# A change to a kernel

A Trainium2 kernel in Tile. Each change is traced through the code before it is run; then its result is given, and at the end why.

## The inputs

From the reference program:

~~~python
D_MODEL = 2048
BATCH = 1
SEQ = 128
DEPTH = 2
DEC_BATCH = 1
DEC_SEQ = 128
PAST_LEN = 128
GRID_W = 64
HEAD_DIM = 128
MLA_HEADS = D_MODEL // (2 * HEAD_DIM)
MLA_Q_LORA = 3 * D_MODEL // 8
MLA_KV_LORA = D_MODEL // 4
MLA_NOPE_DIM = 128
MLA_ROPE_DIM = 64
MLA_V_DIM = 128
GQA_HEADS = D_MODEL // (2 * HEAD_DIM)
GQA_KV_HEADS = 2
DIFF_HEADS = D_MODEL // (2 * HEAD_DIM)
D_FF = ((8 * D_MODEL // 3 + 255) // 256) * 256
CONV_W = 3
ROPE_BASE = 10000.0
EPS = 1e-6
Q_BLOCK = 128
N_EVEN = (DEPTH + 1) // 2
N_ODD = DEPTH // 2
N_IN_AB = MLA_Q_LORA + MLA_KV_LORA + MLA_ROPE_DIM + (GQA_HEADS + 2 * GQA_KV_HEADS) * HEAD_DIM
N_IN_C = DIFF_HEADS * (2 * HEAD_DIM + 2 * HEAD_DIM + 2 * HEAD_DIM)
MLA_SCALE = (MLA_NOPE_DIM + MLA_ROPE_DIM) ** -0.5
HEAD_SCALE = HEAD_DIM ** -0.5
kernel_name = "hybrid_mla_gqa_diffattn_convffn_prefix_dit_step"
~~~

The reference program's inputs, by name, type and shape:

~~~text
x_prompt: float32 [1, 128, 2048]
x_sample: float32 [1, 128, 2048]
cache_mla_ckv: float32 [1, 1, 128, 512]
cache_mla_krope: float32 [1, 1, 128, 64]
cache_gqa_k: float32 [1, 1, 128, 2, 128]
cache_gqa_v: float32 [1, 1, 128, 2, 128]
cache_diff_k: float32 [1, 1, 128, 8, 2, 128]
cache_diff_v: float32 [1, 1, 128, 8, 256]
c: float32 [1, 2048]
c_ctx: float32 [2048]
w_ada: float32 [2, 2048, 12288]
b_ada: float32 [2, 12288]
g_norm_mix: float32 [2, 2048]
g_norm_ffn: float32 [2, 2048]
w_in_ab: float32 [1, 2048, 2880]
g_mla_q: float32 [1, 768]
w_mla_q_up: float32 [1, 768, 1536]
g_mla_kv: float32 [1, 512]
w_mla_kv_up: float32 [1, 512, 2048]
g_gqa_q: float32 [1, 128]
g_gqa_k: float32 [1, 128]
w_out_ab: float32 [1, 2048, 2048]
w_in_c: float32 [1, 2048, 6144]
lambda_q1: float32 [1, 128]
lambda_k1: float32 [1, 128]
lambda_q2: float32 [1, 128]
lambda_k2: float32 [1, 128]
g_diff_sub: float32 [1, 256]
w_out_c: float32 [1, 2048, 2048]
w_ffn_up: float32 [2, 2048, 11264]
w_ffn_conv: float32 [2, 3, 11264]
b_ffn_conv: float32 [2, 11264]
w_ffn_down: float32 [2, 5632, 2048]
g_final: float32 [2048]
~~~

## The kernel

This version passes the check below. Parts that the changes do not touch are left out, as marked.

~~~python
# ... lines 1 to 5 stand in the diff
from concourse import mybir
from concourse._compat import with_exitstack
F32 = mybir.dt.float32
F32R = mybir.dt.float32r
BF16 = mybir.dt.bfloat16
AF = mybir.ActivationFunctionType
ALU = mybir.AluOpType
AX = mybir.AxisListType
PSUM = bass.MemoryType.PSUM
P = 128
D = 2048
KD = D // P
T = 128
# ... lines 19 to 21 left out
NL = 2
# ... lines 23 to 27 left out
NFF = D_FF // P
# ... lines 29 to 32 left out
_FIELDS = [
    ("ident", 128), ("ones", 128), ("inv", 5), ("mhalf", 16),
# ... lines 35 to 40 left out
_AT = {}
# ... lines 42 to 54 left out
LAST_LATE = ([(c, k) for c in range(3) for k in range(8)] + [(c, k) for c in range(3) for k in range(8, 14)]
# ... lines 56 to 63 left out
FEATS += [(1, j, q) for j in (1, 0) for q in range(4)]
FEATS += [(1, 2, 0)]
FEATS += [(1, j, q) for j in (4, 3) for q in range(4)]
FEATS += [(1, 5, 1), (1, 5, 2), (1, 5, 3)]
# ... lines 68 to 77 stand in the diff
    small = ctx.enter_context(tc.tile_pool(name="small", bufs=4))
    pacc = ctx.enter_context(tc.tile_pool(name="pacc", bufs=3, space=PSUM))
# ... lines 80 to 93 stand in the diff
    def C(name):
        a, w = _AT[name]
        return cst[:, a:a + w]
    ident, ones = C("ident"), C("ones")
# ... lines 98 to 102 left out
    scl = T_(keep, [P, NL, 2, KD, 2], "scl")
    condw = T_(keep, [P, KD, 32], "condw")
    pool.memset(condw, 0.0)
    act.activation(condw[:, :, 0:2], C("cond").rearrange("p (k r) -> p k r", r=2), AF.Silu)
# ... lines 107 to 113 stand in the diff
            if next(g, chains) is chains:
                chains.remove(g)
    def start(g):
        if next(g, chains) is not chains:
            chains.append(g)
    def flush():
        while chains:
# ... lines 121 to 123 left out
    def stat_add(st, src, n):
# ... lines 125 to 133 left out
        else:
            pool.tensor_tensor(out=st["acc"], in0=st["acc"], in1=sq, op=ALU.add)
    def rstd(cols, n):
        v = T_(small, [P, 2], "rv")
        at = 0
        for ps in cols:
            w = n // len(cols)
            dve.tensor_scalar(out=v[:, at:at + w], in0=ps, scalar1=EPS, scalar2=None, op0=ALU.add)
            at += w
# ... lines 143 to 147 left out
    def att_bank():
        return T_(ppool["att"], [P, 512], "att", bufs=3)
    def stat_rstd(st, width, bank=bank):
        ps = bank()
# ... lines 152 to 156 left out
    def diagonal(r, cols):
        dg = T_(tmp, [P, 2 * T], "diag", bufs=1)
        for i, c in enumerate(cols):
# ... lines 160 to 162 left out
    def spread(dg, cols=(0, 1), bank=bank):
        ps = bank()
        n = len(cols) * T
        pe.matmul(ps[:, :n], ones, dg[:, :n], start=True, stop=True)
        return ps[:, :n]
    def split(out_hi, out_lo, src, pin=lambda i: i):
        pin(act.copy(out_hi, src))
        pin(dve.tensor_tensor(out=out_lo, in0=src, in1=out_hi.bitcast(F32), op=ALU.subtract))
    fine = [False]
    class Weights:
        def __init__(self, src, nblk, per_tile, cycle=0):
            self.src, self.nblk, self.per = src, nblk, per_tile
            self.cycle = cycle
            self.at, self.blocks = 0, []
            self.half = None
        def load(self):
            raw = T_(wpool, [P, 4, 512], "raw").rearrange("p g n -> p (g n)")
            sp.dma_start(out=raw, in_=self.src[self.at])
            self.at += 1
            return raw
        def ahead(self, pin):
            if not self.half:
                self.half = [self.load(), 0]
            raw, lo = self.half
            self.blocks += self.halves(raw, lo, pin)
            self.half = None if lo else [raw, 8]
        def halves(self, raw, lo, pin=lambda i: i):
            wh = T_(wpool, [P, 1024], "wh", F32R, bufs=4)
            wl = T_(wpool, [P, 1024], "wl", F32R, bufs=4)
            split(wh, wl, raw[:, lo * P:(lo + 8) * P], pin)
            return [(wh[:, b * P:(b + 1) * P], wl[:, b * P:(b + 1) * P]) for b in range(8)]
        def chunk(self):
            while len(self.blocks) < self.nblk:
# ... lines 196 to 199 left out
                if self.cycle:
                    n = min(n, self.cycle - self.at * n % (-(-self.cycle // n) * n))
                n *= self.nblk if self.per < TB else 1
                raw = T_(wpool, [P, 4, 512], "raw").rearrange("p g n -> p (g n)")
                sp.dma_start(out=raw[:, :n * P], in_=self.src[self.at, :, :n * P])
                self.at += 1
                n0 = FINE if fine[0] else 8
                for lo in range(0, n, n0):
                    hi = min(lo + n0, n)
                    w = (hi - lo) * P
                    if lo % 8 == 0:
                        wh_ = T_(wpool, [P, 1024], "wh", F32R, bufs=4)
                        wl_ = T_(wpool, [P, 1024], "wl", F32R, bufs=4)
                    at = lo % 8 * P
                    wh, wl = wh_[:, at:at + w], wl_[:, at:at + w]
                    split(wh, wl, raw[:, lo * P:hi * P])
                    for b in range(hi - lo):
                        s = slice(b * P, (b + 1) * P)
                        self.blocks.append((wh[:, s], wl[:, s]))
# ... lines 219 to 225 stand in the diff
        count = [0] * 3
        for n, (c, k) in enumerate(order):
            if mid and n == len(order) // 2:
                mid()
# ... lines 230 to 232 left out
            a, b = count[c] == 0, count[c] == KD - 1
            count[c] += 1
            pin(pe.matmul(ps[c][:, :NT], wh, xh(k), start=a, stop=False))
            pin(pe.matmul(ps[c][:, :NT], wh, xl(k), start=False, stop=False))
# ... lines 237 to 243 stand in the diff
            k = (i + first) % (last + 1)
            wh, wl = blocks[k]
            fixed(pe.matmul(ps[:, :n], wh, xh(k), start=(i == 0), stop=False))
            fixed(pe.matmul(ps[:, :n], wh, xl(k), start=False, stop=False))
            if between and i == (last + 1) // 2:
                between()
            fixed(pe.matmul(ps[:, :n], wl, xh(k), start=False, stop=(i == last)))
        return ps[:, :n]
    ada = {"i": 2, "t": 0, "due": 0.0}
    feat = {"i": 0, "unit": None, "due": 0.0}
    stage = ["ab"]
    pinned = [False]
    done = set()
    later = []
    def row_tile(l, j, q, t, odd="draw"):
        src = A["w_ada"][l, j, q, t]
        if t % 2 == 0 or odd != "draw":
            raw = T_(wpool, [P, 4, 512], "raw") if odd == "raw" and t % 2 else T_(wpool, [P, 4, 512], "araw", bufs=1)
            sp.dma_start(out=raw, in_=src)
            return [raw[:, g] for g in range(4)]
        out = []
        for h in range(2):
            raw = T_(wpool, [P, 2, 512], "draw", bufs=2)
            sp.dma_start(out=raw, in_=src[:, 2 * h:2 * h + 2])
            out += [raw[:, g] for g in range(2)]
        return out
    def load_half(j, h, raws):
        out = []
        for t in (0, 1):
            if raws:
                raw = T_(wpool, [P, 4, 512], "raw")
                sp.dma_start(out=raw, in_=A["w_ada"][0, j, 0, 2 * h + t])
# ... lines 276 to 280 left out
    def half_unit(j, h, raws, pin=lambda i: i):
        ps = T_(ppool["ada"], [P, 512], "ada", bufs=1)
        for k in range(KD):
            g = k % 4
            pin(pe.matmul(ps[32 * g:32 * g + 32, :NT], condw[:, k, :], raws[k],
                          start=(k < 4), stop=(k >= KD - 4), skip_group_check=True))
        am = T_(tmp, [P, 512], "am", bufs=1)
        act.copy(am[:, :NT], ps[:, :NT])
        pt = T_(ppool["ada"], [P, 512], "ada", bufs=1)
        for b in range(2):
            pe.transpose(pt[:, b * P:(b + 1) * P], am[:, b * P:(b + 1) * P], ident)
        at = slice(2 * h, 2 * h + 2)
        out = mod[:, 0, j, at]
        dve.tensor_reduce(out=out, in_=pt[:, :NT].rearrange("p (b g r) -> p b r g", b=2, g=4)[:, :, 0:2],
                          axis=AX.X, op=ALU.add)
        dve.tensor_tensor(out=out, in0=out, in1=vector("bada", 0, j, 0)[:, at], op=ALU.add)
        if j == 1:
            dve.scalar_tensor_tensor(out=scl[:, 0, 0, at], in0=out, scalar=1.0,
                                     in1=vector("gmix", 0, 0, 0)[:, at], op0=ALU.add, op1=ALU.mult)
        if h == 1:
            done.add((0, j, 0))
    def vector(name, l, j, q):
        at = (l * _AT[name][1] // NL) + j * KD + 4 * q
        return C(name)[:, at:at + 4, None].to_broadcast([P, 4, 2])
    def ada_finish(l, j, q):
        got = dict(ada)
# ... lines 307 to 310 left out
        def turn(pin=None):
            pt = bank() if pin else T_(ppool["ada"], [P, 512], "ada", bufs=1)
            pin = pin or (lambda i: i)
            for b in range(4):
                pin(pe.transpose(pt[:, b * P:(b + 1) * P], got["am"][:, b * P:(b + 1) * P], ident))
            out = mod[:, l, j, 4 * q:4 * q + 4]
            dve.tensor_reduce(out=out, in_=pt.rearrange("p (b g r) -> p b r g", b=4, g=4)[:, :, 0:2],
                              axis=AX.X, op=ALU.add)
            biased(l, j, q)
        return [copy, turn]
    def biased(l, j, q):
        out = mod[:, l, j, 4 * q:4 * q + 4]
        dve.tensor_tensor(out=out, in0=out, in1=vector("bada", l, j, q), op=ALU.add)
        scales(l, j, q, out)
    def scales(l, j, q, out):
        if j in (1, 4):
            dve.scalar_tensor_tensor(out=scl[:, l, j // 4, 4 * q:4 * q + 4], in0=out, scalar=1.0,
                                     in1=vector("gmix" if j == 1 else "gffn", l, 0, q),
# ... lines 329 to 337 stand in the diff
            out = mod[:, l, j, 4 * q + t]
            halves = [(0, 4)] if whole and t % 2 == 0 else [(0, 2), (2, 2)]
            part = T_(small, [P, 2], "part") if len(halves) > 1 else None
            for g, n in halves:
                raw = T_(wpool, [P, 4, 512], "araw", bufs=1) if n == 4 else T_(wpool, [P, 2, 512], "draw", bufs=2)
                sp.dma_start(out=raw, in_=A["w_ada"][l, j, q, t][:, g:g + n])
                for c in range(2):
                    if whole:
# ... lines 346 to 352 stand in the diff
                        accum_out=out[:, c:c + 1] if g + n == 4 else part[:, c:c + 1]))
                    if (t, g + n, c) == (3, 4, 1):
                        scales(l, j, q, mod[:, l, j, 4 * q:4 * q + 4])
                    yield n / 4
    def feature_step():
        if feat["unit"] is None:
            feat["unit"] = feature_unit(*FEATS[feat["i"]], stage[0][:3] == "ffn")
        cost = next(feat["unit"])
        if FEATS[feat["i"]] in done:
            feat["i"] += 1
            feat["unit"] = None
        return cost
    def sum_rows(t, raw, ps=None):
        if t == 0:
            ada["ps"] = ps or T_(ppool["ada"], [P, 512], "ada", bufs=1)
        for g in range(4):
# ... lines 369 to 375 stand in the diff
        if ada["i"] >= until:
            return
        l, j, q = ROWS[ada["i"]]
        t, g = divmod(ada["t"], 4)
        if g == 0:
            ada["raw"] = row_tile(l, j, q, t, "raw" if ada["i"] < 4 else "draw" if ada["i"] < 8 else "araw")
        if g == 3:
            sum_rows(t, ada["raw"])
        ada["t"] += 1
        if ada["t"] == 16:
            later.extend(ada_finish(l, j, q))
            ada["i"] += 1
            ada["t"] = 0
    def pump(rows, feats=0.0, until=None):
        until = until or RLIMIT[stage[0]]
        step()
        ada["due"] += rows
        while ada["due"] >= 0.25:
            if ada["i"] >= until and not later:
                ada["due"] = 0.0
                break
            ada["due"] -= 0.25
            row_step(until)
        feat["due"] += feats
        while feat["due"] >= 0.5 and feat["i"] < FLIMIT[stage[0]]:
            feat["due"] -= feature_step()
    def ensure(l, j, qs=range(4)):
        for u in [(l, j, q) for q in qs]:
            while u in ROWS and ada["i"] <= ROWS.index(u):
                row_step()
            while u in FEATS and u not in done:
                feature_step()
            while u not in done:
                later.pop(0)()
# ... lines 410 to 416 stand in the diff
            pin(eng.tensor_tensor(out=hx[:, c, NT:2 * NT], in0=h, in1=hx[:, c, :NT].bitcast(F32),
                                  op=ALU.subtract))
        for c in chunks:
            h = T_(tmp, [P, NT], "nt", bufs=4)
            pin(dve.tensor_tensor(out=h, in0=x[:, c], in1=rb, op=ALU.mult))
            for g in range(2):
# ... lines 423 to 425 left out
                if g == 0:
                    pin(dve.tensor_scalar(out=h[:, s], in0=h[:, s], scalar1=a_, scalar2=b_,
                                          op0=ALU.mult, op1=ALU.add))
                else:
                    pin(act.activation(h[:, s], h[:, s], AF.Identity, scale=a_, bias=b_))
            pin(act.copy(hx[:, c, :NT], h))
            lows.append((c, h))
            if not fixed or len(lows) > 1:
                low(*lows.pop(0))
        for c, h in lows:
            low(c, h)
    def modulated(st, l, which, W, fixed):
        ensure(l, 3 * which + 1)
        ensure(l, 3 * which)
        while later:
            later.pop(0)()
        u = ROWS[ada["i"]]
# ... lines 443 to 450 left out
        modulate(hx, rb, l, which, range(KD), fixed)
        ada["i"] += 1
        rest = ada_finish(*u)
        def last_rows():
# ... lines 455 to 461 stand in the diff
            W.ahead(lambda i: i)
        return hx, ps, [last_rows, turn]
    def residual(ps, l, which, c, st=None):
        for g in range(2):
            s = slice(g * T, (g + 1) * T)
            dve.scalar_tensor_tensor(out=x[:, c, s], in0=ps[:, s],
                                     scalar=mod[:, l, 3 * which + 2, c, g:g + 1],
                                     in1=x[:, c, s], op0=ALU.mult, op1=ALU.add)
        if st is not None:
            stat_add(st, x[:, c], KD)
    def rope(dst, src, heads, half, cn, sn):
# ... lines 473 to 475 left out
        for a in range(0, P, 2 * half):
            lo, hi = slice(a, a + half), slice(a + half, a + 2 * half)
            for to, of in ((hi, lo), (lo, hi)):
# ... lines 479 to 481 left out
        dve.tensor_tensor(out=dst, in0=dst, in1=t[:, :heads], op=ALU.add)
    def softmax_parts(s, mx, sums, rs, const, p):
# ... lines 484 to 486 left out
        if rs is None:
# ... lines 488 to 491 left out
        for g, c in ((0, slice(0, T)), (1, slice(T, 3 * T))):
            act.activation(p[:, c], s[:, c], AF.Exp, bias=nmx[:, g:g + 1],
                           scale=const if rs is None else rs[:, g:g + 1],
                           accum_out=sums[:, g:g + 1])
    def transposed(pl, p):
        pt = T_(ppool["att"], [P, 512], "att", bufs=3)
        for b in range(3):
            pe.transpose(pt[:, b * T:(b + 1) * T], p[:, b * T:(b + 1) * T], ident)
        o = T_(pl, [P, 3 * T], "pT", bufs=2)
        act.copy(o, pt[:, :3 * T])
        return o
    def head_ab(pl, pairs, rs, v, hx, c):
        s = T_(ppool["att"], [P, 512], "att", bufs=3)
        for g, ks in ((0, slice(0, T)), (1, slice(T, 3 * T))):
            for i, (q, k) in enumerate(pairs):
# ... lines 507 to 510 left out
        p = T_(pl, [P, 3 * T], "p", bufs=2)
# ... lines 512 to 516 left out
        yield
        pT = transposed(pl, p)
        yield
        o = T_(ppool["att"], [P, 512], "att", bufs=3)
        pe.matmul(o[:, 0:T], v(0), pT[:, 0:T], start=True, stop=True)
        pe.matmul(o[:, T:NT], v(1), pT[:, T:2 * T], start=True, stop=False)
        pe.matmul(o[:, T:NT], v(2), pT[:, 2 * T:], start=False, stop=True)
# ... lines 524 to 531 stand in the diff
                kr = T_(ab, [P, 3 * T], "kr")
# ... lines 533 to 543 stand in the diff
                rsm = T_(ab, [P, 2], "rsmla")
                pr = T_(pj, [P, 15, NT], "proj")
                ck, kb, vb = pr[:, 6:10], pr[:, 11:13], pr[:, 13:15]
                sq, sk = stat_init(), stat_init()
                def queries(c):
# ... lines 549 to 554 left out
                    if c == 5:
                        yield
                        yield
# ... lines 558 to 560 left out
                def latents(c):
                    stat_add(sk, ck[:, c], 4)
                    if c == 3:
                        yield
                        yield
                        r = stat_rstd(sk, 512)
                        yield
                        dg = diagonal(r, (0, 1))
                        yield
                        rb = spread(dg)
                        for i in range(4):
# ... lines 572 to 574 left out
                            for g, to in ((0, slice(0, T)), (1, slice(2 * T, 3 * T))):
                                split(kv_in[:, i, 0, to], kv_in[:, i, 1, to],
                                      ck[:, i, g * T:(g + 1) * T])
                        sp.dma_start(out=A["o_ckv"], in_=ck[:, :, 0:T])
                def key_rope():
                    act.copy(kr[:, 0:T], pr[:, 10, 0:T])
                    sp.dma_start(out=A["o_krope"], in_=kr[0:64, 0:T])
                    rope(kr[:, None, 2 * T:], pr[:, 10:11, T:], 1, 32, "rcm", "rsm")
                    yield
                def keys(c):
                    s2 = T_(tmp, [P, NT], "sq", bufs=2)
                    act.activation(s2, kb[:, c], AF.Square)
                    yield
# ... lines 588 to 592 left out
                    yield
                    dg = diagonal(r, (0, 1))
                    yield
                    dve.scalar_tensor_tensor(out=kb[:, c], in0=kb[:, c], scalar=C("gkn"),
                                             in1=spread(dg), op0=ALU.mult, op1=ALU.mult)
                    act.copy(kg[:, c, 0:T], kb[:, c, 0:T])
# ... lines 599 to 601 left out
                def values(c):
                    pt = T_(ppool["att"], [P, 512], "att", bufs=3)
                    for g in range(2):
                        pe.transpose(pt[:, g * T:(g + 1) * T], vb[:, c, g * T:(g + 1) * T], ident)
                    act.copy(vg[:, 0, c], pt[:, 0:T])
                    act.copy(vg[:, 2, c], pt[:, T:NT])
                    if c == 1:
                        sp.dma_start(out=A["o_gqa_v"], in_=vg[:, 0])
                    yield
                def finish(c):
                    if c < 6:
                        start(queries(c))
                    elif c < 10:
                        start(latents(c - 6))
                    elif c == 10:
                        start(key_rope())
                    elif c < 13:
                        start(keys(c - 11))
                    elif c == 14:
                        start(values(0))
                    elif c == 15:
                        start(values(1))
                def part(W, k0, n, first, rate, between=None, **kw):
                    for c in range(23):
                        ps = gemm(W.chunk(), lambda k: hx[:, k0 + k, :NT], lambda k: hx[:, k0 + k, NT:2 * NT])
                        to = pr[:, c] if c < 15 else qb[:, c - 15]
                        if first:
                            act.copy(to, ps)
                        else:
                            dve.tensor_tensor(out=to, in0=to, in1=ps, op=ALU.add)
                        if between:
                            between(c)
                        pump(rate, **kw)
                second = {}
                def second_half(c):
                    if c == 2:
                        second[1] = load_half(1, 1, False)
                    elif c == 8:
                        half_unit(1, 1, second[1])
                        second[0] = load_half(0, 1, False)
                    elif c == 15:
                        half_unit(0, 1, second[0])
                    elif c > 15:
                        pump(2 * RATE["in"], until=4)
                for h in range(2):
                    modulate(hx, rb0, 0, 0, range(2 * h, 2 * h + 2))
                    W = Weights(A["w_in_ab"][3 * h:3 * h + 3], 2, 8, cycle=23)
# ... lines 649 to 652 left out
                W = Weights(A["w_in_ab"][6:], 4, 4, cycle=23)
                for q in range(1, 4):
# ... lines 655 to 658 left out
                        caches()
                        load_row()
                    modulate(hx, rb0, 0, 0, range(4 * q, 4 * q + 4))
                    if q < 3:
# ... lines 663 to 669 stand in the diff
                WK = Weights(A["w_kv_up"], 4, 4)
                qh, qlo = (lambda k: ql[:, k, :NT]), (lambda k: ql[:, k, NT:])
                kh, klo = (lambda k: kv_in[:, k, 0]), (lambda k: kv_in[:, k, 1])
                qn, qr = {}, None
                def gqa_query(h):
# ... lines 675 to 677 left out
                    yield
# ... lines 679 to 686 left out
                def gqa(h):
                    k = kg[:, h // 4]
                    return head_ab(hp, [(qb[:, h], k)], rsb[:, h], lambda b: vg[:, b, h // 4], o, 8 + h)
                def mla(h, qnh, qrh, knh, vh):
                    half = slice(64 * (h % 2), 64 * (h % 2) + 64)
                    return head_ab(hp, [(qnh, knh), (qrh[half], kr[half])], rsm,
# ... lines 693 to 695 left out
                for h in range(8):
                    if h % 2 == 0:
                        for i in range(2):
                            ps = gemm(WQ.chunk(), qh, qlo)
                            qn[h + i] = T_(hp, [P, NT], "qn", bufs=4)
# ... lines 701 to 705 left out
                        qr = T_(hp, [P, NT], "qr", bufs=2)
# ... lines 707 to 713 left out
                    kn = T_(hp, [P, 3 * T], "kn", bufs=2)
# ... lines 715 to 717 left out
                    vt = T_(hp, [P, 3 * T], "vt", bufs=2)
                    act.copy(vt, ps)
                    pump(RATE["heads"], FRATE["heads"])
                    def values_and_head(h, vt, *a):
                        pt = T_(ppool["att"], [P, 512], "att", bufs=3)
                        for b in range(3):
                            pe.transpose(pt[:, b * T:(b + 1) * T], vt[:, b * T:(b + 1) * T], ident)
                        vm = T_(hp, [P, 3, P], "vm", bufs=2)
                        act.copy(vm.rearrange("p b d -> p (b d)"), pt[:, :3 * T])
                        yield
                        yield from mla(h, *a, vm)
# ... lines 729 to 731 left out
        W = Weights(A["w_out_ab"], KD, 1)
        oh, ol = (lambda k: o[:, k, :NT]), (lambda k: o[:, k, NT:2 * NT])
        for c in range(KD):
            fine[0] = c >= KD - QUIET[1]
            residual(gemm(W.chunk(), oh, ol, first=8), l, 0, c, st)
            quiet = c >= KD - QUIET[1]
            pump(0 if quiet else RATE["out0"], 0 if quiet else FRATE["out0"])
    def mixer_c(cp, hx, W, ready, todo, st):
        l = 1
        lm = T_(cp, [P, 2], "lm")
# ... lines 742 to 748 stand in the diff
        dve.scalar_tensor_tensor(out=nlam, in0=ex[:, 1:2], scalar=-LAMBDA_INIT, in1=ex[:, 0:1],
                                 op0=ALU.add, op1=ALU.subtract)
        xh, xl = (lambda k: hx[:, k, :NT]), (lambda k: hx[:, k, NT:2 * NT])
        product = lambda: ready.pop(0) if ready else gemm(W.chunk(), xh, xl, between=todo.pop(0) if todo else None)
        T_(cp, [P, SHIFT // 4 - 24], "pad")
        o_all = T_(cp, [P, KD, ROW], "oall", F32R)
        def project(h):
            q = T_(cp, [P, 2, NT], "dq", bufs=2)
            k = T_(cp, [P, 2, 3 * T], "dk", bufs=2)
            v = T_(cp, [P, 3, 2 * P], "dv", bufs=2)
            sp.dma_start(out=k[:, :, T:2 * T], in_=A["cache_diff_k"][:, 2 * h:2 * h + 2])
            sp.dma_start(out=v[:, 1], in_=A["cache_diff_v"][:, h])
# ... lines 761 to 763 left out
            for dst, to in ((q, T), (k, 2 * T)):
                for i in range(2):
                    ev = T_(cp, [P, NT], "dev", bufs=2)
# ... lines 767 to 770 left out
            sp.dma_start(out=A["o_diff_k"][:, 2 * h:2 * h + 2], in_=k[:, :, 0:T])
            pt = T_(ppool["att"], [P, 512], "att", bufs=3)
            for i in range(2):
                ev = T_(cp, [P, NT], "dev", bufs=2)
# ... lines 775 to 781 left out
            sp.dma_start(out=A["o_diff_v"][:, h], in_=v[:, 0])
            return q, k, v
        def attend(h, q, k, v):
            mx = T_(small, [P, 2, 2], "dmx")
            sums = T_(small, [P, 2, 2], "dsums")
            pj = []
            for j in range(2):
                s = T_(ppool["att"], [P, 512], "att", bufs=3)
# ... lines 790 to 792 left out
                p = T_(cp, [P, 3 * T], f"p{j}", bufs=1)
                softmax_parts(s, mx[:, j], sums[:, j], None, HEAD_SCALE, p)
                pj.append(p)
# ... lines 796 to 799 left out
            for g, ks in ((0, slice(0, T)), (1, slice(T, 3 * T))):
                dve.tensor_scalar(out=pj[1][:, ks], in0=pj[1][:, ks], scalar1=nl[:, g:g + 1],
                                  scalar2=None, op0=ALU.mult)
                dve.scalar_tensor_tensor(out=pj[0][:, ks], in0=pj[0][:, ks],
                                         scalar=rec[:, 0, g:g + 1], in1=pj[1][:, ks],
                                         op0=ALU.mult, op1=ALU.add)
            yield
            pT = transposed(cp, pj[0])
            yield
            o = T_(ppool["att"], [P, 512], "att", bufs=3)
# ... lines 810 to 813 left out
            on = T_(cp, [P, 2, NT], "on", bufs=1)
# ... lines 815 to 818 left out
            pool.tensor_scalar(out=var, in0=ss, scalar1=1.0 / 256, scalar2=EPS,
                               op0=ALU.mult, op1=ALU.add)
# ... lines 821 to 827 left out
            yield
            pt = T_(ppool["att"], [P, 512], "att", bufs=3)
# ... lines 830 to 834 left out
            split(o_all[:, 2 * h:2 * h + 2, :NT], o_all[:, 2 * h:2 * h + 2, NT:2 * NT], src)
# ... lines 836 to 839 left out
        W = Weights(A["w_out_c"], KD, 1)
        oh, ol = (lambda k: o_all[:, k, :NT]), (lambda k: o_all[:, k, NT:2 * NT])
        ready = first_three(W, oh, ol, LAST_LATE)
        for c in range(KD):
            fine[0] = c >= KD - QUIET[2]
            residual(ready.pop(0) if ready else gemm(W.chunk(), oh, ol), l, 0, c, st)
# ... lines 846 to 849 left out
        while later:
            later.pop(0)()
    def ffn(hx, W, ready, todo, l, st):
        xh, xl = (lambda k: hx[:, k, :NT]), (lambda k: hx[:, k, NT:2 * NT])
# ... lines 854 to 866 stand in the diff
                y3 = y.rearrange("p (g t) -> p g t", g=2)
                p3 = ps.rearrange("p (g t) -> p g t", g=2)
                pin(dve.scalar_tensor_tensor(out=y3[:, :, 1:], in0=p3[:, :, :T - 1],
                                             scalar=cw[:, 0, m:m + 1], in1=y3[:, :, 1:],
                                             op0=ALU.mult, op1=ALU.add))
                pin(dve.scalar_tensor_tensor(out=y3[:, :, :T - 1], in0=p3[:, :, 1:],
                                             scalar=cw[:, 2, m:m + 1], in1=y3[:, :, :T - 1],
                                             op0=ALU.mult, op1=ALU.add))
                if early:
                    W.ahead(pin)
                return y
            def up(q):
                gs = []
                for i in range(q * KQ, (q + 1) * KQ):
# ... lines 881 to 886 left out
                    act.activation(gate, gate, AF.Silu)
                    dve.tensor_tensor(out=val, in0=gate, in1=val, op=ALU.mult)
                    g = T_(fp, [P, ROW], "g", F32R, bufs=KQ)
                    split(g[:, :NT], g[:, NT:2 * NT], val)
                    gs.append(g)
# ... lines 892 to 904 left out
            while feat["i"] < FLIMIT[stage[0]]:
                feature_step()
    with banks("pab") as ppool["ada"]:
        ppool["att"] = ppool["ada"]
        for c in range(0, KD, 4):
# ... lines 910 to 916 stand in the diff
                act.activation(sq[-1], x[:, c:c + 4], AF.Square)
            for a, b in ((0, 1), (2, 3), (0, 2)):
                dve.tensor_tensor(out=sq[a], in0=sq[a], in1=sq[b], op=ALU.add)
# ... lines 920 to 928 stand in the diff
        W = Weights(A["w_up"][0], KD, 1)
        hx, ready, todo = modulated(st, 0, 1, W, False)
    stage[0] = "ffn0"
# ... lines 932 to 938 stand in the diff
        load_cw(1)
        st = stat_init()
        mixer_c(cp, hx, W, ready, todo, st)
        W = Weights(A["w_up"][1], KD, 1)
        hx, ready, todo = modulated(st, 1, 1, W, True)
    stage[0] = "ffn1"
    st = stat_init()
    ffn(hx, W, ready, todo, 1, st)
    rb = norm_scale(st)
    for c in range(KD):
        dve.scalar_tensor_tensor(out=x[:, c], in0=x[:, c], scalar=C("gfin")[:, c:c + 1], in1=rb,
# ... lines 950 to 955 stand in the diff
    col = np.tile(np.arange(GRID_W), n_rows).astype(np.float32)
    n_freq = rot_dim // 4
    freqs = np.float32(10000.0) ** (-np.arange(n_freq, dtype=np.float32) / np.float32(n_freq))
    ang = np.concatenate([row[:, None] * freqs, col[:, None] * freqs], axis=-1).astype(np.float32)
# ... lines 960 to 963 left out
def _feat(v):
    v = v.reshape(*v.shape[:-1], -1, P)
    return np.moveaxis(v, -1, 0)
def _blocks(w, order, per_tile):
    k, m = w.shape
    w = w.reshape(k // P, P, m // P, P)[:, :, order]
    w = w.transpose(2, 1, 0, 3)
    n = len(order)
# ... lines 972 to 976 left out
def _layout(i):
    f = {}
    f["ident"] = np.eye(P, dtype=np.float32)
    f["ones"] = np.ones((P, P), np.float32)
# ... lines 981 to 994 left out
    a["wconv"] = _feat(np.concatenate([i["w_ffn_conv"], i["b_ffn_conv"][:, None]], 1))
    xs = np.stack([i["x_prompt"][0], i["x_sample"][0]])
    a["xT"] = xs.reshape(2, T, KD, P).transpose(3, 2, 0, 1)
    a["cache_ckv"] = i["cache_mla_ckv"][0, 0].reshape(T, 4, P).transpose(2, 1, 0)
    kr = i["cache_mla_krope"][0, 0].T
    a["cache_krope"] = np.concatenate([kr, kr], 0)
    a["cache_gqa_k"] = i["cache_gqa_k"][0, 0].transpose(2, 1, 0)
    a["cache_gqa_v"] = i["cache_gqa_v"][0, 0]
# ... lines 1003 to 1025 left out
    order = [b + 2 * h + j for h in range(8) for b in (0, 16, 32) for j in range(2)]
    a["w_in_c"] = _blocks(i["w_in_c"][0], order, 1)
    a["w_out_c"] = _blocks(i["w_out_c"][0], range(16), 1)
    order = [b + m for m in range(NFF) for b in (0, NFF)]
# ... lines 1030 to 1038 left out
def kernel(**inputs):
# ... lines 1040 to 1043 left out
    A = {}
    for n, a in arrays.items():
        A[n] = nc.dram_tensor(n, a.shape, F32, kind="ExternalInput").ap()
    for n, s in _OUTS.items():
        A[n] = nc.dram_tensor(n, s, F32, kind="ExternalOutput").ap()
# ... lines 1049 to 1061 left out
~~~

## The check

Each version is built for the chip and then run in the instruction-level simulator with its race detector on. The run must end, and the outputs must be finite and agree with the reference within bounds. A version can fail by a data race, a semaphore race, a deadlock, NaN or inf, wrong values, a read of memory that it has not written, or a refusal by the build. The simulator fills memory that was never written with NaN and refuses most reads of bytes that still belong to an earlier tile. Tile gives a tile its slot at its first write; tiles of one tag take their slots in the order in which the code first writes them, while other ready work may be reordered; a deadlock over slots is found when the kernel is built. The race detector takes semaphore waits and drains, with what follows from them, as order. Queue order serves between TensorE's matmuls and transposes, except in the row-tile case below; on another engine it does not order a compute instruction's write after an earlier compute instruction's read, whatever the distance. It also counts as data races, when nothing orders them, two engines on one PSUM bank and 32-partition quadrant, reads included; two matmuls from different row tiles of one tiling mode into one bank and quadrant; and two Pool instructions in which different Q7 cores both read or both write the same 16 partitions, the cores being counted from each operand's start partition. A wait on an engine's compute instruction covers its earlier compute instructions. Most reads of SBUF or PSUM bytes last written under another tensor's name are refused, padding included.

## Change 1, to the kernel above

~~~diff
--- before.py
+++ after.py
@@ -1,5 +1,5 @@
 import math
-from contextlib import ExitStack
+from contextlib import ExitStack, contextmanager
 import numpy as np
 import concourse.bass as bass
 import concourse.tile as tile
@@ -68,10 +68,272 @@
 RLIMIT = {"ab": 14, "ffn0": 15, "c": 18, "ffn1": 19}
 FLIMIT = {"ab": 6, "ffn0": 18, "c": 26, "ffn1": 29}
 INV = {2048: 0, 768: 1, 512: 2, 128: 3, 256: 4}
+ENGINES = ["SP", "PE", "Activation", "DVE", "Pool"]
+HOP = 120.0
+BATCH = 600.0
+PATIENCE = 2500.0
+AHEAD = 450
+REACH = 300
+class Wall:
+    engine = None
+    def __init__(self, pools):
+        self.pools, self.need, self.after, self.est = pools, None, [], 0.0
+def AS_IS(i):
+    return i
+def size(ap):
+    n = 1
+    for s in ap.ap[1:]:
+        n *= s[1]
+    return n
+_masks = {}
+def mask(b):
+    shape = b.tensor.shape
+    row = 1
+    for s in list(shape)[1:]:
+        row *= s
+    key = (row, b.offset, tuple(tuple(s) for s in b.ap))
+    if key in _masks:
+        return _masks[key]
+    cell = max(1, row // 1024)
+    at = b.offset % row
+    starts = [at]
+    dims = [tuple(s) for s in b.ap[1:]]
+    span = 1
+    while dims and dims[-1][0] <= max(span, cell):
+        s, n = dims.pop()
+        span = (n - 1) * s + span
+    for s, n in dims:
+        starts = [a + s * k for a in starts for k in range(n)]
+    m = 0
+    for a in starts:
+        lo, hi = a // cell, (a + span - 1) // cell
+        m |= ((1 << (hi - lo + 1)) - 1) << lo
+    out = m
+    _masks[key] = out
+    return out
+class Op:
+    def __init__(self, n, ins):
+        self.n, self.ins = n, ins
+        self.engine = str(ins.engine).split(".")[-1]
+        self.after = []
+        self.est = 0.0
+        self.main = self.low = self.set = False
+        self.late = 0.0
+        kind = type(ins).__name__
+        aps = [a for a in list(ins.ins) + list(ins.outs) if getattr(a, "bass_ap", None) is not None]
+        w = max(size(a) for a in aps)
+        two = sum(size(a) == w for a in ins.ins if getattr(a, "bass_ap", None) is not None)
+        self.bytes = 0
+        if self.engine == "SP":
+            o = ins.outs[0]
+            self.bytes = 4 * size(o) * o.ap[0][1]
+            self.cost = 330.0
+        elif kind == "InstMatmult":
+            mv = ins.ins[0]
+            n = size(mv)
+            self.main = mv.dtype == F32R
+            self.late = 170.0
+            if self.main:
+                self.cost = n * 0.4427
+            elif ins.outs[0].ap[0][1] == 32:
+                self.cost = 0.43 * n
+            else:
+                self.cost = max((1 if ins.is_transpose else 2) * (n * 0.843 + 1), 110.0)
+        elif self.engine == "DVE":
+            if kind == "InstCustomDveAnt":
+                self.cost, self.late, self.low = 138 + 1.042 * w, 160.0, True
+            elif kind == "InstTensorScalarPtr" and two == 1 and w >= 128 and len(aps) <= 3:
+                self.cost, self.late = 140 + 0.5 * w, 80.0
+            else:
+                self.cost, self.late = 80 + 1.045 * w, 80.0
+        elif self.engine == "Activation":
+            self.cost, self.late = 160 + 0.84 * w, 40.0
+            if kind == "InstActivation":
+                self.cost += 60 + 140 * (len(ins.outs) > 1)
+        else:
+            self.cost = 700.0 if kind == "InstTensorTensor" and w < 8 else 250 + 2.7 * w
+class Order:
+    def __init__(self, tc, nc):
+        self.tc, self.nc = tc, nc
+        self.home, self.turn = {}, {}
+        self.gone, self.wall = {}, {}
+    def tile(self, pl, ap, tag, bufs):
+        name = ap.tensor.name
+        key = (pl.id, tag)
+        line = self.turn.setdefault(key, [])
+        self.home[name] = (key, len(line), bufs or pl._bufs, pl.id, pl.space == PSUM)
+        line.append(name)
+    @contextmanager
+    def pool(self, **kw):
+        space = kw.get("space")
+        with self.tc.tile_pool(**kw) as p:
+            self.wall[p.id] = Wall(self.gone.get(space, ()))
+            yield p
+        self.gone[space] = self.gone.get(space, ()) + (p.id,)
+    def settle(self):
+        block = [i for i in self.nc.cur_bb.bb.instructions if type(i).__name__ != "BassTilePoolBoundary"]
+        ops = [Op(n, i) for n, i in enumerate(block)]
+        self.depend(ops)
+        for line in self.place(ops).values():
+            for a, b in zip(line, line[1:]):
+                self.tie(b, a)
+        for line in self.turn.values():
+            firsts = [self.first[n] for n in line if n in self.first]
+            for a, b in zip(firsts, firsts[1:]):
+                if a.engine != b.engine:
+                    self.tie(b, a)
+    def tie(self, b, a):
+        self.tc.add_manual_dep(b.ins, a.ins.name, mybir.DependencyInfo(
+            mybir.DependencyClass.NoSync, mybir.DependencyReason.DATA), reason="order")
+    def depend(self, ops):
+        wrote, read, users = {}, {}, {}
+        self.first = {}
+        pool_users, walls = {}, []
+        for op in ops:
+            op.uses = []
+            for aps, out in ((op.ins.ins, False), (op.ins.outs, True)):
+                for a in aps:
+                    b = getattr(a, "bass_ap", None)
+                    if b is not None and b.tensor.name in self.home:
+                        op.uses.append((b, out))
+                        users.setdefault(b.tensor.name, {})[op] = True
+                        pool_users.setdefault(self.home[b.tensor.name][3], {})[op] = True
+        for op in ops:
+            need = {}
+            for b, out in op.uses:
+                name = b.tensor.name
+                m = 1 if self.home[name][4] else mask(b)
+                for w, o in wrote.get(name, ()):
+                    if w & m:
+                        need[o] = True
+                if m == 1 and not out:
+                    for r, o in read.get(name, ()):
+                        if o.engine == op.engine:
+                            need.setdefault(o, False)
+                if out:
+                    for r, o in read.get(name, ()):
+                        if r & m:
+                            need[o] = True
+                    wrote[name] = [(w, o) for w, o in wrote.get(name, ()) if w & ~m] + [(m, op)]
+                    read[name] = [(r, o) for r, o in read.get(name, ()) if r & ~m]
+                else:
+                    read.setdefault(name, []).append((m, op))
+                if name not in self.first:
+                    self.first[name] = op
+                    key, n, bufs, pid, _ = self.home[name]
+                    line = self.turn[key]
+                    if n and line[n - 1] in self.first:
+                        need.setdefault(self.first[line[n - 1]], False)
+                    if n >= bufs:
+                        for o in users.get(line[n - bufs], ()):
+                            need.setdefault(o, True)
+                    elif pid in self.wall:
+                        wall = self.wall[pid]
+                        if wall.need is None:
+                            wall.need = {o: False for q in wall.pools for o in pool_users.get(q, ())}
+                            walls.append(wall)
+                        need[wall] = False
+            need.pop(op, None)
+            op.need = need
+        for op in walls + ops:
+            for o in op.need:
+                o.after.append(op)
+        self.walls = walls
+    def place(self, ops):
+        lines = {}
+        ready = {}
+        for op in self.walls + ops:
+            op.left = len(op.need)
+        done_walls = [w for w in self.walls if not w.left]
+        def release(o, x):
+            o.est = max(o.est, x)
+            o.left -= 1
+            if not o.left:
+                if isinstance(o, Wall):
+                    for k in o.after:
+                        release(k, o.est)
+                else:
+                    ready.setdefault(o.engine, []).append(o)
+                    dirty.add(o.engine)
+        dirty = set(ENGINES)
+        for op in ops:
+            if not op.left:
+                ready.setdefault(op.engine, []).append(op)
+                op.est = 0.0
+        engines = ENGINES
+        for w in done_walls:
+            for k in w.after:
+                release(k, 0.0)
+        mains = [o for o in ops if o.main]
+        front = 0
+        free = {e: 0.0 for e in engines}
+        best = {e: None for e in engines}
+        mode = ["r"]
+        end_dma = [0.0]
+        def choose(e):
+            c = ready.get(e)
+            if c and e != "PE":
+                limit = mains[front].n + (AHEAD if e == "SP" else REACH) if front < len(mains) else 1 << 30
+                c = [o for o in c if o.n <= limit]
+            if not c:
+                return None
+            t = free[e]
+            now = [o for o in c if o.est <= t + 30]
+            if e == "PE":
+                big = [o for o in now if o.main]
+                sides = [o for o in now if not o.main]
+                if sides and (mode[0] == "f" or not big or sum(o.cost for o in sides) >= BATCH
+                              or t - min(o.est for o in sides) >= PATIENCE):
+                    return t, min(sides, key=lambda o: o.n)
+                if big:
+                    return t, min(big, key=lambda o: o.n)
+            elif now:
+                o = min(now, key=lambda o: o.n)
+                if o.low:
+                    soon = [k for k in c if not k.low and k.est < t + o.cost * 0.5 and k.n < o.n + 400]
+                    if soon:
+                        o = min(soon, key=lambda k: k.est)
+                        return o.est, o
+                return t, o
+            o = min(c, key=lambda o: (o.est, o.n))
+            return max(t, o.est), o
+        left = len(ops)
+        while left:
+            for e in dirty:
+                best[e] = choose(e)
+            dirty = set()
+            e = min((x for x in engines if best[x]), key=lambda x: best[x][0])
+            t, op = best[e]
+            ready[e].remove(op)
+            lines.setdefault(e, []).append(op)
+            left -= 1
+            cost, late = op.cost, op.late
+            if e == "PE":
+                m = "r" if op.main else "f"
+                if m != mode[0]:
+                    cost += 90
+                    mode[0] = m
+            if e == "SP":
+                end_dma[0] = max(t + 1300, end_dma[0]) + op.bytes / 400.0
+                done = end_dma[0] + 900
+            else:
+                done = t + cost + late
+            free[e] = t + cost
+            op.set = True
+            dirty.add(e)
+            if op.main:
+                while front < len(mains) and mains[front].set:
+                    front += 1
+                dirty |= {"SP", "DVE", "Activation", "Pool"}
+            for o in op.after:
+                data = o.need[op] and not (e == "PE" and o.engine == "PE")
+                release(o, (done + (0 if o.engine == e else HOP)) if data else t)
+        return lines
 @with_exitstack
 def step_kernel(ctx: ExitStack, tc: tile.TileContext, A: dict):
     nc = tc.nc
     pe, dve, act, pool, sp = nc.tensor, nc.vector, nc.scalar, nc.gpsimd, nc.sync
+    order = Order(tc, nc)
     keep = ctx.enter_context(tc.tile_pool(name="keep", bufs=1))
     wpool = ctx.enter_context(tc.tile_pool(name="wpool", bufs=3))
     tmp = ctx.enter_context(tc.tile_pool(name="tmp", bufs=2))
@@ -80,14 +342,16 @@
     pmisc = ctx.enter_context(tc.tile_pool(name="pmisc", bufs=1, space=PSUM))
     ppool = {}
     def banks(name):
-        return tc.tile_pool(name=name, bufs=1, space=PSUM)
+        return order.pool(name=name, bufs=1, space=PSUM)
     uid = [0]
     def nm(s):
         uid[0] += 1
         return f"{s}_{uid[0]}"
     def T_(pl, shape, tag, dt=F32, bufs=None):
         kw = {} if bufs is None else {"bufs": bufs}
-        return pl.tile(shape, dt, tag=tag, name=nm(tag), **kw)
+        ap = pl.tile(shape, dt, tag=tag, name=nm(tag), **kw)
+        order.tile(pl, ap, tag, bufs)
+        return ap
     T_(wpool, [P, 48], "pad", bufs=1)
     cst = T_(keep, [P, NCONST], "cst")
     sp.dma_start(out=cst, in_=A["cst"])
@@ -107,7 +371,7 @@
     condb = T_(keep, [P, 2, D], "condb")
     def load_cw(l):
         ada["cw"] = T_(keep, [P, 4, 2 * NFF], "convw")
-        tc.keep_in_program_order(sp.dma_start(out=ada["cw"], in_=A["wconv"][:, l]))
+        (sp.dma_start(out=ada["cw"], in_=A["wconv"][:, l]))
     chains = []
     def step():
         for g in list(chains):
@@ -219,7 +483,7 @@
             out, self.blocks = self.blocks[:self.nblk], self.blocks[self.nblk:]
             return out
     def first_three(W, xh, xl, order, mid=None, fixed=False):
-        pin = tc.keep_in_program_order if fixed else lambda i: i
+        pin = AS_IS if fixed else lambda i: i
         raws = [W.load() for _ in range(3)]
         ps = [T_(pacc, [P, 512], "acc") for _ in range(3)]
         blocks = {(c, h): W.halves(raws[c], 8 * h) for c, h in ((0, 0), (1, 0), (2, 0), (0, 1))}
@@ -237,7 +501,7 @@
             pin(pe.matmul(ps[c][:, :NT], wl, xh(k), start=False, stop=b))
         return [p[:, :NT] for p in ps]
     def gemm(blocks, xh, xl, n=NT, first=0, between=None):
-        fixed = lambda i: tc.keep_in_program_order(i) if between else i
+        fixed = lambda i: (i) if between else i
         ps = T_(pacc, [P, 512], "acc")
         last = len(blocks) - 1
         for i in range(last + 1):
@@ -329,9 +593,9 @@
                                      op0=ALU.add, op1=ALU.mult)
         done.add((l, j, q))
     def load_row():
-        tc.keep_in_program_order(sp.dma_start(out=condb, in_=A["condb"]))
+        (sp.dma_start(out=condb, in_=A["condb"]))
         for r in range(2):
-            tc.keep_in_program_order(act.activation(condb[:, r], condb[:, r], AF.Silu))
+            (act.activation(condb[:, r], condb[:, r], AF.Silu))
     def feature_unit(l, j, q, whole):
         at = _AT["bada"][0] + (l * 6 + j) * KD + 4 * q
         for t in range(4):
@@ -346,7 +610,7 @@
                         junk = T_(feat["pool"], [P, D], "junk")[:, :n * 512]
                     else:
                         junk = T_(tmp, [P, n * 512], "junk", BF16, bufs=1)
-                    tc.keep_in_program_order(dve.tensor_tensor_reduce(
+                    (dve.tensor_tensor_reduce(
                         out=junk, in0=raw.rearrange("p g n -> p (g n)"), in1=condb[:, c, g * 512:(g + n) * 512],
                         scale=1.0, scalar=cst[:, at + t:at + t + 1] if g == 0 else part[:, c:c + 1],
                         op0=ALU.mult, op1=ALU.add,
@@ -369,7 +633,7 @@
             i = pe.matmul(ada["ps"][32 * g:32 * g + 32, :], condw[:, 4 * t + g, :], raw[g],
                           start=(t == 0), stop=(t == 3), skip_group_check=True)
             if pinned[0]:
-                tc.keep_in_program_order(i)
+                (i)
     def row_step(until=len(ROWS)):
         if later:
             later.pop(0)()
@@ -410,7 +674,7 @@
     def norm_scale(st):
         return spread(diagonal(stat_rstd(st, D), (0, 1)))
     def modulate(hx, rb, l, which, chunks, fixed=False):
-        pin = tc.keep_in_program_order if fixed else lambda i: i
+        pin = AS_IS if fixed else lambda i: i
         lows = []
         def low(c, h):
             eng = dve if (c % 4 == 0 if fixed else c % 2 == 0) else pool
@@ -455,7 +719,7 @@
             sum_rows(3, raws[3])
             rest[0]()
         def turn():
-            rest[1](tc.keep_in_program_order)
+            rest[1](AS_IS)
         ps = first_three(W, lambda k: hx[:, k, :NT], lambda k: hx[:, k, NT:2 * NT],
                          AS_MADE if fixed else IN_TURN, lambda: sum_rows(2, raws[2]), fixed)
         if fixed:
@@ -524,8 +788,8 @@
         split(hx[:, c, :NT], hx[:, c, NT:2 * NT], o[:, :NT])
     def mixer_ab(hx, rb0, st):
         l = 0
-        with tc.tile_pool(name="ab", bufs=1) as ab:
-            with tc.tile_pool(name="abp", bufs=1) as pj:
+        with order.pool(name="ab", bufs=1) as ab:
+            with order.pool(name="abp", bufs=1) as pj:
                 T_(ab, [P, SHIFT // 4], "pad")
                 kv_in = T_(ab, [P, 4, 2, 3 * T], "kv_in", F32R)
                 ckc = T_(pj, [P, 4, T], "ckc")
@@ -533,11 +797,11 @@
                 kg = T_(ab, [P, 2, 3 * T], "kg")
                 vg = T_(ab, [P, 3, 2, P], "vg")
                 def caches():
-                    tc.keep_in_program_order(sp.dma_start(out=ckc, in_=A["cache_ckv"]))
+                    (sp.dma_start(out=ckc, in_=A["cache_ckv"]))
                     split(kv_in[:, :, 0, T:2 * T], kv_in[:, :, 1, T:2 * T], ckc)
-                    tc.keep_in_program_order(sp.dma_start(out=kr[:, T:2 * T], in_=A["cache_krope"]))
-                    tc.keep_in_program_order(sp.dma_start(out=kg[:, :, T:2 * T], in_=A["cache_gqa_k"]))
-                    tc.keep_in_program_order(sp.dma_start(out=vg[:, 1], in_=A["cache_gqa_v"]))
+                    (sp.dma_start(out=kr[:, T:2 * T], in_=A["cache_krope"]))
+                    (sp.dma_start(out=kg[:, :, T:2 * T], in_=A["cache_gqa_k"]))
+                    (sp.dma_start(out=vg[:, 1], in_=A["cache_gqa_v"]))
                 ql = T_(ab, [P, 6, 2 * NT], "ql", F32R)
                 qb = T_(ab, [P, 8, NT], "qb")
                 rsb = T_(ab, [P, 8, 2], "rsb")
@@ -663,7 +927,7 @@
                         part(W, 4 * q, 4, False, RATE["in"], until=2 * (q + 2))
                     else:
                         part(W, 4 * q, 4, False, RATE["in3"], finish)
-            with tc.tile_pool(name="abh", bufs=1) as hp:
+            with order.pool(name="abh", bufs=1) as hp:
                 o = T_(keep, [P, KD, ROW], "hx", F32R)
                 load_cw(0)
                 WQ = Weights(A["w_q_up"], 6, 2)
@@ -742,7 +1006,7 @@
         la = C("lam")
         dve.tensor_tensor(out=lm, in0=la[:, 0:2], in1=la[:, 2:4], op=ALU.mult)
         ps = att_bank()
-        tc.keep_in_program_order(pe.matmul(ps[:, 0:2], ones, lm, start=True, stop=True))
+        (pe.matmul(ps[:, 0:2], ones, lm, start=True, stop=True))
         ex = T_(cp, [P, 2], "ex")
         act.activation(ex, ps[:, 0:2], AF.Exp)
         nlam = T_(cp, [P, 1], "nlam")
@@ -854,13 +1118,13 @@
         product = lambda: ready.pop(0) if ready else gemm(W.chunk(), xh, xl, between=todo.pop(0) if todo else None)
         WD = Weights(A["w_down"][l], KQ, TB)
         cw = ada["cw"]
-        with tc.tile_pool(name=f"ffn{l}", bufs=1) as fp, banks(f"pffn{l}") as pf:
+        with order.pool(name=f"ffn{l}", bufs=1) as fp, banks(f"pffn{l}") as pf:
             feat["pool"] = pf
             feat["due"] = 0.0
             T_(fp, [P, SHIFT // 4], "pad")
             def conv(m):
                 early = l > 0 and bool(ready)
-                pin = tc.keep_in_program_order if early else lambda i: i
+                pin = AS_IS if early else lambda i: i
                 ps = product()
                 y = T_(fp, [P, NT], "cv", bufs=3)
                 pin(act.activation(y, ps, AF.Identity, scale=cw[:, 1, m:m + 1], bias=cw[:, 3, m:m + 1]))
@@ -910,7 +1174,7 @@
             sp.dma_start(out=x[:, c:c + 4], in_=A["xT"][:, c:c + 4])
         first = {1: load_half(1, 0, False), 0: load_half(0, 0, True)}
         ps = [bank(), att_bank()]
-        with tc.tile_pool(name="squares", bufs=1) as sp_:
+        with order.pool(name="squares", bufs=1) as sp_:
             sq = []
             for c in range(0, KD, 4):
                 sq.append(T_(sp_, [P, 4, NT], "sq4", bufs=4))
@@ -920,9 +1184,9 @@
             for c in range(4):
                 for g in range(2):
                     pe.matmul(ps[g][:, 0:1], sq[0][:, c, g * T:(g + 1) * T], inv(D), start=(c == 0), stop=(c == 3))
-        half_unit(1, 0, first[1], tc.keep_in_program_order)
+        half_unit(1, 0, first[1], AS_IS)
         rb0 = spread(diagonal(rstd([p[:, 0:1] for p in ps], 2), (0, 1)))
-        half_unit(0, 0, first[0], tc.keep_in_program_order)
+        half_unit(0, 0, first[0], AS_IS)
         hx = T_(keep, [P, KD, ROW], "hx", F32R)
         st = stat_init()
         mixer_ab(hx, rb0, st)
@@ -932,7 +1196,7 @@
     st = stat_init()
     ffn(hx, W, ready, todo, 0, st)
     stage[0] = "c"
-    with tc.tile_pool(name="cc", bufs=1) as cp, banks("pc") as ppool["ada"]:
+    with order.pool(name="cc", bufs=1) as cp, banks("pc") as ppool["ada"]:
         ppool["att"] = ppool["ada"]
         W = Weights(A["w_in_c"], KD, 1)
         hx, ready, todo = modulated(st, 1, 0, W, True)
@@ -950,6 +1214,7 @@
                                  op0=ALU.mult, op1=ALU.mult)
         if c % 4 == 3:
             sp.dma_start(out=A["o_y"][:, c - 3:c + 1], in_=x[:, c - 3:c + 1])
+    order.settle()
 def _rope_tables(rot_dim):
     n_rows = T // GRID_W
     row = np.repeat(np.arange(n_rows), GRID_W).astype(np.float32)
~~~

### Trace

1. Hunks in order.
- Import of `contextmanager`.
- New `Wall`, `AS_IS`, `mask`, `Op`, `Order`: a list scheduler that emits NoSync manual edges.
- `order = Order(tc, nc)`. `banks` and pools `ab`, `abp`, `abh`, `ffn{l}`, `squares`, `cc` go through `order.pool`.
- `T_` records each tile's key `(pl.id, tag)`, its index and its `bufs`.
- `keep_in_program_order` is removed in `load_cw`, `first_three`, `gemm`, `load_row`, `feature_unit`, `sum_rows`, `modulate`, `turn`, `caches`, the `lam` matmul, `conv` and both `half_unit` calls.
- `order.settle()` is called after the last `o_y` DMA.
- No instruction, shape, dtype, tag or `bufs` value changes, so operand legality and space are as before.

2. Which way does an edge point? `tie(b, a)` calls `add_manual_dep(b.ins, a.ins.name, ...)`, with `a` earlier in the line. The documented form is `add_manual_dep(from_inst, to_inst.name, ...)`, which could mean "b before a". The sibling helper `issue_after(ins)` adds an edge "to `ins` from each instruction the block traces", and those instructions queue behind `ins`. So "from" is the dependant, `b` follows `a`, and the direction is right.

3. Can the edges cause a race? They only add order; Tile still derives RAW, WAR and WAW waits from access history. `depend` feeds only `place` and the ties between first accesses in `settle`, so a mistake in it gives an order that disagrees with a true dependency. That is a cycle at build time, not a missing wait. The question is therefore whether `need` contains every order Tile enforces.

4. Is `mask` conservative?
- `hx`-like tile with row at least 16·512 = 8192: `cell` is at least 8.
- The span loop merges a dim when `step <= max(span, cell)` and sets `span = (n-1)*s + span`, which covers the whole range.
- `pr[:, c]`: row 15·256 = 3840, cell 3. Column 0 covers cells 0..85 and column 1 starts at 256//3 = 85. This gives a false overlap, directed forward in program order, which is harmless.
- Broadcast `vector(...)`, dims `[1,4],[0,2]`: step 0 merges and span stays 1, then span becomes 4.
- Partitions are dropped by `offset % row`, which only adds overlaps.
- `wrote` drops an entry only when `w & ~m` is 0. The new writer needed that entry, so a later reader is ordered through it. The same holds for `read`.

The masks miss no overlap.

5. PSUM tiles use `m = 1`. Every write needs the previous writer and all readers, so matmuls on one tile keep program order. For `first_three`, `ps[c]` receives `start=a` first and `stop=b` last. For `half_unit`, k = 0..3 carry `start=True` on quadrants 0..3, then k = 4..15 follow in order. Groups on different tiles may interleave, but live tiles hold separate banks. The Trainium skill, PSUM — Partial Sum Buffer, states that `first_mm` clears bits only in the bank of the output, on the quadrants written. Interleaving therefore cannot break another accumulation.

6. Two readers of one PSUM tile on different engines: `depend` orders reads only when `o.engine == op.engine`. Tile serialises same-bank pairs of two engines within a tensor.
- In `conv`, `act.activation(y, ps, ...)` writes `y`, and both DVE ops read `y3`, so ACT comes first by data.
- In `split(..., o[:, :NT])`, the DVE op reads `out_hi`, written by `act.copy`.
- In `modulate`, `rb` is read only by DVE in the printed lines.
- In `softmax_parts`, the lines 484–491 that form the maximum are left out; the Exp takes `bias=nmx`.

No printed pair of readers lacks a data order.

7. Slots. For tile n of a tag, the first access needs the first access of tile n−1 and all users of tile n−`bufs`.
- `wh`, `bufs=4`: tile 0..3 are free, tile 4 waits on the users of tile 0, and tile k waits on those of k−4.
- Tile hands out any free slot, so having k−4 released together with ordered first writes is sufficient. The model is no looser than the allocator.
- `acc` takes `pl._bufs` = 3; `first_three` opens three tiles, and the next `gemm` waits for `residual`, `conv` or the `act.copy` in `project` to finish with the first.

8. Do those slot edges stay acyclic? `users` is filled for the whole program, so an edge can point to a later instruction. It closes a loop only if a user of tile k−bufs depends on tile k.
- `first_three` loads three `raw` tiles (bufs 3) and splits four halves, `(0,0),(1,0),(2,0),(0,1)`, which fill the four `wh`/`wl` slots. Where the last two halves are made is in lines 230–232, left out.
- `cv` (bufs 3) holds gate and value, two live tiles.
- `g` has `bufs=KQ` and KQ tiles per `up(q)`.
- `keep` tag `hx` (bufs 1): `o` follows the users of the first `hx`, which are the `modulate` ops and the `part` gemms, all earlier.

The printed allocations show no user that depends on its successor.

9. Creation order against write order. `line` is in `tile()` order, and the closing loop ties `firsts` in that order across engines.
- Lines 908–922: `ps = [bank(), att_bank()]` is written at the `inv(D)` matmuls, before any other tile of those tags. The body of `bank` is left out.
- `attend`, `values` and `head_ab` write each `att` tile directly after creating it.
- In `project`, `pt = T_(ppool["att"], ...)` is created before the `ev` loop. The lines between that could create another `att` tile (775–781) are left out.
- Unwritten `pad` tiles have no users, and the `in self.first` tests skip them.

10. Scoped pools. A new pool may reuse the bytes of a closed one. `Wall` makes the first `bufs` tiles of each tag wait on all users of every earlier closed pool in that space. For `abh`, opened after `squares` and `abp` close, `gone[None]` holds both. For `pffn0`, it holds `pab`. Those users precede the new pool in program text. `rb` is last read before its pool closes, and the `ready` accumulators come from a pool that stays open. This order is stricter than address reuse requires.

11. State hidden from access patterns. The Trainium skill, DVE: scalar operands, raw-bit mode, write accounting and state across instructions, warns that accumulator state survives instructions and is broken by an intervening DVE instruction. `tensor_tensor_reduce` loses its pin. Its seed travels through memory (`scalar=... part[:, c:c + 1]`, written by `accum_out`), and `Op` costs it as one `InstCustomDveAnt` whose outs enter `uses`. The g = 2 half needs the g = 0 half through `part`. Shared `junk` (bufs 1) chains them again. The ACT `accum_out` is likewise one op with `len(ins.outs) > 1`.

12. Can `place` starve? Non-PE candidates are limited to `n <= mains[front].n + REACH` (300), or + 450 on SP. The front matmul's ordinary needs have smaller `n`. A forward slot edge longer than the limit, or a cycle, would empty `best` and make `min` raise; step 8 shows no cycle in the printed lines. DRAM inputs are only read, and the outputs go to disjoint slices.

13. Weighing. No certain fault appears. The arithmetic is unchanged and the waits remain Tile's. The possible failure is an order cycle, or starvation of `place`, from a constraint the model omits, which would show at build time. The riskiest access is the first write into a reused slot under a forced engine order. It is closed by `for o in users.get(line[n - bufs], ()): need.setdefault(o, True)`, together with `need[wall] = False` for new pools. The version is expected to pass, with a build-time deadlock the next most likely outcome.

Verdict before the run: it passes the check (chance of passing: 66 in 100).

### Result

The version deadlocked.

~~~text
DeadlockException: Deadlock detected!
Tile draw_978_4801 (needed by I-4802, InstDMACopy from kernel.py::607) is waiting for a slot of tag 'draw' of pool 'wpool' (bufs=2); all of that tag's slots are held by draw_964_4724, draw_967_4730.
If the tiles on a line above must be live at the same time, raise bufs= for their tag or give some of them another tag.
  line 1314, in kernel: with tile.TileContext(nc, schedule_with_timeline_sim=True) as tc:
~~~

## Why change 1 failed

Another version passed the same check. Against the failing version:

~~~diff
--- before.py
+++ after.py
@@ -218,7 +218,9 @@
                     read[name] = [(r, o) for r, o in read.get(name, ()) if r & ~m]
                 else:
                     read.setdefault(name, []).append((m, op))
-                if name not in self.first:
+                if name in self.first:
+                    need.setdefault(self.first[name], False)
+                else:
                     self.first[name] = op
                     key, n, bufs, pid, _ = self.home[name]
                     line = self.turn[key]
~~~

The waiting DMA is `sp.dma_start(out=raw, in_=A["w_ada"][l, j, q, t][:, g:g + n])` in `feature_unit`. Both `draw` slots stay held, likely because their readers, the `tensor_tensor_reduce` ops, never issue.

The cause is in `depend`. The slot edges (`users.get(line[n - bufs], ())`, `need[wall]`) sit under `if name not in self.first`, so only a tile's first access gets them. A later write to a disjoint part of an SBUF tile, with no cell in common, has `w & m` equal to 0 and needs neither the first access nor the slot. `place` may put it ahead of the slot's previous users, and `tie` chains each engine's whole line in that order. By the check's rule, a tile has no slot before its first write. The early write can then wait for ops that are tied behind it, or that need an op tied behind it, and its engine stops.

The message does not name that tile. Likely ones are the pieces `wh_[:, at:at + w]` and `wl_[:, at:at + w]` under `fine[0]`, or the chunks `hx[:, c, :NT]`. The same partial writes stand in the passing kernel, where no whole-line ties kept Tile from running other ready work.

The repair's `need.setdefault(self.first[name], False)` puts every access behind the first and so behind the slot edges, which is a cure. Raising `bufs`, as the message suggests, leaves the omission (not run).

On a chip. The build stops while the instructions are being ordered, so no program exists and nothing reaches a chip.

The trace in hindsight. Step 3 asked the right question, "whether `need` contains every order Tile enforces". Step 7 closed it wrongly: "The model is no looser than the allocator." It stated that "the first access needs" the slot edges and assumed that every other access follows the first one.

The printed `depend` shows otherwise: a later write is linked only through `w & m` or `r & m`. Step 4 proved that masks miss no overlap, but no step asked what orders two writes that do not overlap. Running `chunk` with `fine[0]` set would have shown it: the second piece's `act.copy` needs only the `raw` DMA.

Step 10's "stricter than address reuse requires" is false for the same reason, since `need[wall]` also binds only the first access, while `pr`, `kg` and `vg` are written in parts. Step 8's "`o` follows the users of the first `hx`" has the same gap: in `need` only the first access of `o` does, and `head_ab` writes `o` in parts. Step 13 relied on both edges. The cell count in step 4 (255//3 = 256//3 = 85) and the edge direction in step 2 hold.

To carry over. When a change forces a total order per engine from its own dependency model, check that the wait for a free slot or a closed pool reaches every access of a tile, including writes to disjoint parts, and not only the first access in program order.
